# A change to a kernel

A Trainium2 kernel in Tile. Each change is traced through the code before it is run; then its result is given, and at the end why.

## The inputs

From the reference program:

~~~python
D_MODEL = 1024
BATCH = 1
SEQ = 2048
DEPTH = 1
CHUNK = 128
D_MIX = D_MODEL
GA_GROUPS = 4
GA_WIDTH = D_MIX // 4
GA_HEAD = GA_WIDTH // GA_GROUPS
MB_HEADS = 4
MB_WIDTH = 3 * D_MIX // 8
MB_HEAD = MB_WIDTH // MB_HEADS
MB_CONV = 4
SC_HEADS = 6
SC_WIDTH = D_MIX - GA_WIDTH - MB_WIDTH
SC_HEAD = SC_WIDTH // SC_HEADS
EPS = 1e-6
IN_SPLITS = (GA_WIDTH,) * 3 + (MB_WIDTH,) * 5 + (MB_HEADS,) * 2 + (SC_WIDTH,) * 4
D_IN = sum(IN_SPLITS)
kernel_name = "hybrid_gmlp_mlstm_stickbreaking_block"
_first_inputs = setup_inputs
_narrow_inputs = setup_inputs
~~~

The reference program's inputs, by name, type and shape:

~~~text
x: float32 [1, 2048, 1024]
c: float32 [1, 1024]
norm_g: float32 [1, 1024]
w_ada: float32 [1, 1024, 3072]
b_ada: float32 [1, 3072]
w_in: float32 [1, 1024, 4232]
ga_v_norm: float32 [1, 4, 64]
ga_ws: float32 [1, 4, 128, 128]
ga_bs: float32 [1, 4, 128]
mb_conv_w: float32 [1, 4, 768]
mb_conv_b: float32 [1, 768]
mb_b_i: float32 [1, 4]
mb_b_f: float32 [1, 4]
mb_h_norm: float32 [1, 4, 96]
sc_q_norm: float32 [1, 64]
sc_k_norm: float32 [1, 64]
w_out: float32 [1, 1024, 1024]
~~~

## The kernel

This version passes the check below.

~~~python
from contextlib import ExitStack, contextmanager
import concourse.bass as bass
import concourse.tile as tile
from concourse import mybir
from concourse.masks import make_identity
from concourse._compat import with_exitstack
F32 = mybir.dt.float32
F32R = mybir.dt.float32r
BF16 = mybir.dt.bfloat16
AF = mybir.ActivationFunctionType
ALU = mybir.AluOpType
AX = mybir.AxisListType
PSUM = bass.MemoryType.PSUM
DRAM = bass.MemoryType.DRAM
P = 128
SEQ = 2048
NT = SEQ // P
D = 1024
KT = D // P
EPS = 1e-6
BLOCKS = [5, 5, 6]
WMAX = 392
STK = -30
T5 = 6
OFF = dict(au=0, av=256, az=512, bq=768, bk=1152, bv=1536, bo=1920, bz=2304, bi=2688,
           cq=2696, ck=3080, cv=3464, cz=3848)
@with_exitstack
def hybrid_block_kernel(ctx: ExitStack, tc: tile.TileContext, x, c, norm_g, w_ada, b_ada, w_in,
                        ga_v_norm, ga_ws, ga_bs, mb_conv_w, mb_conv_b, mb_b_i, mb_b_f, mb_h_norm,
                        sc_q_norm, sc_k_norm, w_out, out):
    nc = tc.nc
    NBMAX = max(BLOCKS)
    HIGH = [-300]
    const = ctx.enter_context(tc.tile_pool(name="const", bufs=1))
    dram = ctx.enter_context(tc.tile_pool(name="scratch", bufs=1, space=DRAM))
    qkT_d = dram.tile([768, SEQ], F32, name="qkT_d")
    vb_d = dram.tile([SEQ, 4 * 97], F32, name="vb_d")
    gate_d = dram.tile([SEQ, 768], F32, name="gate_d")
    y_d = dram.tile([SEQ, 640], F32, name="y_d")
    ga_d = dram.tile([1, D], F32, name="ga_d")
    yb_d = dram.tile([P, 384], F32, name="yb_d")
    c_d = dram.tile([96, 4 * 97], F32, name="c_d")
    m_d = dram.tile([1, 64 * P], F32, name="m_d")
    k_d = [dram.tile([P, 2, SEQ], F32, name=f"k_d{p}") for p in range(3)]
    v_d = [dram.tile([P, NT, 2, P], F32, name=f"v_d{p}") for p in range(3)]
    ident = const.tile([P, P], F32, name="ident")
    make_identity(nc, ident)
    fold = const.tile([P, 64], F32, name="fold")
    nc.vector.tensor_tensor(fold, ident[:, 0:64], ident[:, 64:128], ALU.add)
    neghalf = const.tile([P, 16], F32, name="neghalf")
    nc.gpsimd.memset(neghalf, -0.5)
    ones_sq = const.tile([P, P], F32, name="ones_sq")
    nc.vector.memset(ones_sq, 1.0)
    ones_row = ones_sq[0:1, :]
    prm = const.tile([P, 36], F32, name="prm")
    wsT = const.tile([P, 4, P], F32, name="wsT")
    vn_bc = const.tile([P, 256], F32, name="vn_bc")
    hn_bc = const.tile([P, 384], F32, name="hn_bc")
    bif_bc = const.tile([P, 2, 4], F32, name="bif_bc")
    c_act = const.tile([P, KT], F32, name="c_act")
    hscale = const.tile([P, D], F32, name="hscale")
    hshift = const.tile([P, D], F32, name="hshift")
    halo = const.tile([P, 6, 3], F32, name="halo")
    nc.gpsimd.memset(halo, 0.0)
    gates = const.tile([P, 2, NT, 4], F32, name="gates")
    gT = const.tile([P, 64], F32, name="gT")
    ex = const.tile([P, 3, 64], F32, name="ex")
    decay = const.tile([P, 64], F32, name="decay")
    R_CW, R_CB, R_BS, R_GQ, R_GK = 0, 24, 30, 34, 35
    ps_ctx = ExitStack()
    pj_ctx = ExitStack()
    pproj = pj_ctx.enter_context(tc.tile_pool(name="pproj", bufs=3, space=PSUM, side="right"))
    pz = ps_ctx.enter_context(tc.tile_pool(name="pz", bufs=2, space=PSUM))
    pat = ps_ctx.enter_context(tc.tile_pool(name="pat", bufs=2, space=PSUM))
    pav = ps_ctx.enter_context(tc.tile_pool(name="pav", bufs=1, space=PSUM))
    lw = ExitStack()
    stg_p = lw.enter_context(tc.tile_pool(name="stg", bufs=2))
    wr_p = lw.enter_context(tc.tile_pool(name="wr", bufs=11))
    rs = ExitStack()
    rp = rs.enter_context(tc.tile_pool(name="rp", bufs=1, side="right"))
    stk = rs.enter_context(tc.tile_pool(name="stk", bufs=2, side="right"))
    tmp = rs.enter_context(tc.tile_pool(name="tmp", bufs=2, side="right"))
    Qst = rp.tile([P, NBMAX, 2, 2, P], F32R, name="Qst")
    @contextmanager
    def prio(off):
        p0 = tc.cur_priority
        tc.cur_priority = p0 + off
        yield
        tc.cur_priority = p0 + (tc.cur_priority - p0 - off)
    def flat(t):
        return t.rearrange("p a t -> p (a t)")
    def t512(name):
        return flat(tmp.tile([P, 4, P], F32, tag="t512", bufs=T5, name=name))
    xtiles = {}
    def load_x(i, j, halves=None):
        if halves is None:
            if j % 4 < 2:
                xt = tmp.tile([P, D], F32, tag="xt", name=f"xt{i}")
            else:
                xt = stk.tile([P, D], F32, tag="aT", bufs=3, name=f"xt{i}")
            nc.sync.dma_start(xt, x[0, i * P:(i + 1) * P, :])
            xtiles[i] = [[xt], None]
        else:
            for hh in range(2):
                nc.sync.dma_start(halves[hh], x[0, i * P:(i + 1) * P, hh * 512:(hh + 1) * 512])
            xtiles[i] = [halves, None]
    def rms_x(i):
        parts = xtiles[i][0]
        ssq = tmp.tile([P, 2], F32, tag="ssq", bufs=6, name=f"ssq{i}")
        for n, xp in enumerate(parts):
            junk = tmp.tile([P, D], BF16, tag="t512", bufs=T5, name=f"junk{i}_{n}")
            nc.scalar.activation(junk[:, :xp.shape[1]], xp, AF.Square, accum_out=ssq[:, n:n + 1])
        s0 = ssq[:, 0:1]
        if len(parts) == 2:
            nc.gpsimd.tensor_tensor(s0, s0, ssq[:, 1:2], ALU.add)
        nc.gpsimd.tensor_scalar(s0, s0, 1.0 / D, EPS, ALU.mult, ALU.add)
        nc.gpsimd.tensor_tensor(s0, s0, neghalf[:, 0:1], ALU.pow)
        xtiles[i][1] = s0
    def x_cols(i, c0, c1):
        parts = xtiles[i][0]
        return parts[0][:, c0:c1] if len(parts) == 1 else parts[c0 // 512][:, c0 % 512:(c1 - 1) % 512 + 1]
    def mod_x(i, c0, c1, eng=None):
        xc = x_cols(i, c0, c1)
        nc.vector.scalar_tensor_tensor(xc, xc, xtiles[i][1], hscale[:, c0:c1], ALU.mult, ALU.mult)
        (eng or nc.gpsimd).tensor_tensor(xc, xc, hshift[:, c0:c1], ALU.add)
    def vg_halves(i):
        return [tmp.tile([P, 2 * NBMAX * 64], F32, tag=tag, bufs=1, name=f"x{i}{tag}")[:, 0:512] for tag in ("va", "gu")]
    def get_x(i, j):
        load_x(i, j % 2)
        rms_x(i)
        for hh in range(len(xtiles[i][0])):
            w = D // len(xtiles[i][0])
            mod_x(i, hh * w, (hh + 1) * w)
    ntag = [0]
    split = {}
    def load_w(src, segs, kp):
        st = stg_p.tile([P, 2, WMAX], F32, tag="st", name=f"st{ntag[0]}_{kp}")
        o = 0
        for c0, w in segs:
            nc.sync.dma_start(st[:, :, o:o + w],
                              src[kp * 256:(kp + 1) * 256, c0:c0 + w].rearrange("(a p) f -> p a f", p=P))
            o += w
        return st
    def weights(src, segs, kps=range(KT // 2), staged=None):
        W = sum(w for _, w in segs)
        tiles = []
        key = segs[0][0]
        made = split.setdefault(key, {})
        for kp in kps:
            if kp * 2 in made:
                for k in (2 * kp, 2 * kp + 1):
                    wt = wr_p.tile([P, 2, WMAX], F32R, tag="wr", name=f"wr{ntag[0]}_{k}")
                    nc.sync.dma_start(wt[:, :, :W].bitcast(F32), made[k])
                    tiles.append(wt)
                continue
            st = staged[kp] if staged else load_w(src, segs, kp)
            for a in range(2):
                wt = wr_p.tile([P, 2, WMAX], F32R, tag="wr", name=f"wr{ntag[0]}_{kp}_{a}")
                nc.scalar.copy(wt[:, 0, :W], st[:, a, :W])
                (nc.vector if a == 0 else nc.gpsimd).tensor_tensor(
                    wt[:, 1, :W], st[:, a, :W], wt[:, 0, :W].bitcast(F32), ALU.subtract)
                made[2 * kp + a] = dram.tile([P, 2, W], F32, name=f"w_d{key}_{2 * kp + a}")
                nc.sync.dma_start(made[2 * kp + a], wt[:, :, :W].bitcast(F32))
                tiles.append(wt)
        ntag[0] += 1
        return tiles
    def c_segs(p):
        segs = [(OFF["cq"] + p * P, P), (OFF["ck"] + p * P, P), (OFF["cv"] + p * P, P)]
        return segs + [(OFF["bi"], 8)] if p == 0 else segs
    ht_p = lw.enter_context(tc.tile_pool(name="ht", bufs=1))
    hT = ht_p.tile([P, 2, KT, NBMAX * P], F32R, name="hT")
    wad_buf = [big[:, hh * 4:hh * 4 + 4, :] for big in
               [rp.tile([P, 8, 512], F32, tag=f"kv{n}", name=f"wad{n}") for n in range(2)] for hh in range(2)]
    rows = tmp.tile([36, P], F32, tag="t512", bufs=T5, name="rows")
    crow = tmp.tile([8, P], F32, tag="t512", bufs=T5, name="crow")
    brow = [stk.tile([P, 512], F32, tag="bb", bufs=4, name=f"brow{n}") for n in range(4)]
    for n in (2, 0, 3, 1):
        nc.gpsimd.memset(brow[n], 0.0)
    g_bc = [stk.tile([P, 512], F32, tag="be", bufs=3, name=f"g_bc{n}") for n in range(2)]
    def ada_load(half):
        for n, c0 in enumerate((1024 + 512 * half, 512 * half)):
            for hh in range(2):
                nc.sync.dma_start(wad_buf[2 * n + hh], w_ada[0, 512 * hh:512 * hh + 512, c0:c0 + 512]
                                  .rearrange("(k p) f -> p k f", p=P))
    def ada(half):
        cs = slice(half * 512, half * 512 + 512)
        for n, c0 in enumerate((1024 + 512 * half, 512 * half)):
            pa = flat(pat.tile([P, 4, P], F32, tag="at", name=f"pada{half}_{n}"))
            acc = brow[c0 // 512]
            w0, w1 = wad_buf[2 * n], wad_buf[2 * n + 1]
            for k in range(6):
                nc.vector.scalar_tensor_tensor(acc, (w0 if k < 4 else w1)[:, k % 4, :], c_act[:, k:k + 1], acc,
                                               ALU.mult, ALU.add)
            for k in (6, 7):
                nc.tensor.matmul(pa, lhsT=c_act[:, k:k + 1].to_broadcast([P, P]), rhs=w1[:, k % 4, :],
                                 start=k == 6, stop=False)
            nc.tensor.matmul(pa, lhsT=ones_sq, rhs=acc, start=False, stop=True)
            if n == 0:
                nc.vector.scalar_tensor_tensor(hscale[:, cs], pa, 1.0, g_bc[half], ALU.add, ALU.mult)
            else:
                nc.scalar.copy(hshift[:, cs], pa)
    nc.sync.dma_start(crow, c.rearrange("o (k p) -> (o k) p", p=P))
    for n in (2, 0, 3, 1):
        nc.sync.dma_start(brow[n][0:1, :], b_ada[:, n * 512:(n + 1) * 512])
    ada_load(0)
    for n in range(2):
        nc.sync.dma_start(g_bc[n], norm_g[:, n * 512:(n + 1) * 512].broadcast_to([P, 512]))
    nc.gpsimd.dma_start(rows[R_CW:R_CW + 24, :], mb_conv_w.rearrange("o t (m p) -> (o t m) p", p=P))
    nc.gpsimd.dma_start(rows[R_CB:R_CB + 6, :], mb_conv_b.rearrange("o (m p) -> (o m) p", p=P))
    nc.gpsimd.dma_start(rows[R_BS:R_BS + 4, :], ga_bs.rearrange("o g p -> (o g) p"))
    for r, gsrc in ((R_GQ, sc_q_norm), (R_GK, sc_k_norm)):
        for hh in range(2):
            nc.gpsimd.dma_start(rows[r:r + 1, hh * 64:(hh + 1) * 64], gsrc)
    pcr = pat.tile([P, 4, P], F32, tag="at", name="pcr")
    nc.tensor.transpose(pcr[:, 0, 0:8], crow, ident[0:8, 0:8])
    sg0 = tmp.tile([P, KT], F32, tag="sg", bufs=1, name="sg0")
    nc.scalar.activation(sg0, pcr[:, 0, 0:8], AF.Sigmoid)
    nc.vector.tensor_tensor(c_act, pcr[:, 0, 0:8], sg0, ALU.mult)
    NB0 = BLOCKS[0]
    staged = {}
    for j in range(NB0):
        halves = None
        if j == 4:
            halves = vg_halves(4)
        elif j == 5:
            halves = [t512(f"x5_{hh}") for hh in range(2)]
        load_x(j, j, halves)
        if j < 2:
            staged[j] = load_w(w_in[0], c_segs(0), j)
    ada(0)
    for j in range(NB0):
        rms_x(j)
        if j == 0:
            wt0 = weights(w_in[0], c_segs(0), range(0, 2), staged)
    ada_load(1)
    pr = pat.tile([P, 4, P], F32, tag="at", name="pr")
    nc.tensor.transpose(pr[:, 0, 0:36], rows, ident[0:36, 0:36])
    nc.vector.tensor_copy(prm, pr[:, 0, 0:36])
    nc.vector.tensor_scalar(prm[:, R_GQ:R_GQ + 1], prm[:, R_GQ:R_GQ + 1], 0.125, None, ALU.mult)
    for j in (2, 3):
        staged[j] = load_w(w_in[0], c_segs(0), j)
    def hT_half(i, j, hh):
        cols = slice(j * P, (j + 1) * P)
        ks = slice(hh * 4, hh * 4 + 4)
        pt = (pat.tile([P, 4, P], F32, tag="at", name=f"pt{i}_{hh}") if i < BLOCKS[0] else
              pproj.tile([P, 512], F32, tag="proj", name=f"pt{i}_{hh}").rearrange("p (k t) -> p k t", k=4))
        for k in range(4):
            kk = hh * 4 + k
            nc.tensor.transpose(pt[:, k, :], x_cols(i, kk * P, (kk + 1) * P), ident)
        nc.scalar.copy(hT[:, 0, ks, cols], pt)
        nc.vector.tensor_tensor(hT[:, 1, ks, cols], pt, hT[:, 0, ks, cols].bitcast(F32), ALU.subtract)
    def proj_tc(ps, wt, j, W, ks=range(KT)):
        cols = slice(j * P, (j + 1) * P)
        for k in ks:
            nc.tensor.matmul(ps, lhsT=hT[:, 0, k, cols], rhs=wt[k][:, 0, :W], start=k == 0, stop=False)
            nc.tensor.matmul(ps, lhsT=hT[:, 0, k, cols], rhs=wt[k][:, 1, :W], start=False, stop=False)
            nc.tensor.matmul(ps, lhsT=hT[:, 1, k, cols], rhs=wt[k][:, 0, :W], start=False, stop=k == KT - 1)
            yield 3 * W / 2.4
    def c_proj(b, t0, nb, p):
        segs = c_segs(p)
        W = sum(w for _, w in segs)
        if t0 > 0:
            T0 = t0 * P
            for s0 in range(0, T0, 512):
                s1 = min(s0 + 512, T0)
                nc.sync.dma_start(Kst[:, :, s0:s1].bitcast(F32), k_d[p][:, :, s0:s1])
                nc.sync.dma_start(Vst[:, s0 // P:s1 // P].bitcast(F32), v_d[p][:, s0 // P:s1 // P])
        with prio(HIGH[0]):
            wt = weights(w_in[0], segs)
        for j in range(nb):
            ps = pproj.tile([P, 512], F32, tag="proj", name=f"pc{p}_{t0 + j}")
            yield from proj_tc(ps[:, :W], wt, j, W)
            nxt = c_evac(b, t0, p, j, ps)
            next(nxt)
            if j > 0:
                run(prev)
            prev = nxt
        run(prev)
    def c_evac(b, t0, p, j, ps):
        i = t0 + j
        if p == 0:
            nc.vector.tensor_tensor(gates[:, :, i, :], ps[:, 384:392].rearrange("p (a h) -> p a h", a=2),
                                    bif_bc, ALU.add)
        sq = tmp.tile([P, 4, 64], F32, tag="sq", bufs=1, name=f"sq{p}_{i}")
        nc.scalar.activation(sq.rearrange("p a d -> p (a d)"), ps[:, 0:256], AF.Square)
        rr = tmp.tile([P, 4], F32, tag="rr", name=f"rr{p}_{i}")
        nc.vector.tensor_reduce(rr, sq, AX.X, ALU.add)
        nc.gpsimd.tensor_scalar(rr, rr, 1.0 / 64, EPS, ALU.mult, ALU.add)
        nc.gpsimd.tensor_tensor(rr, rr, neghalf[:, 0:4], ALU.pow)
        nc.scalar.copy(Vst[:, i, :, 0:64], ps[:, 256:384].rearrange("p (h d) -> p h d", h=2))
        nc.vector.tensor_tensor(Vst[:, i, :, 64:128], ps[:, 256:384].rearrange("p (h d) -> p h d", h=2),
                                Vst[:, i, :, 0:64].bitcast(F32), ALU.subtract)
        qk = tmp.tile([P, 4, 2, 64], F32, tag="t512", bufs=T5, name=f"qk{p}_{i}")
        nc.vector.tensor_tensor(qk, ps[:, 0:256].rearrange("p (a d) -> p a d", a=4).unsqueeze(2)
                                .to_broadcast([P, 4, 2, 64]),
                                rr.unsqueeze(2).unsqueeze(3).to_broadcast([P, 4, 2, 64]), ALU.mult)
        yield
        pt = pat.tile([P, 4, P], F32, tag="at", name=f"pq{p}_{i}")
        for a in range(4):
            nc.tensor.transpose(pt[:, a, :], qk[:, a].rearrange("p r d -> p (r d)"), ident)
        ks = Kst[:, :, i * P:(i + 1) * P]
        gq, gk = prm[:, R_GQ:R_GQ + 1], prm[:, R_GK:R_GK + 1]
        nc.scalar.activation(ks, pt[:, 2:4, :], AF.Copy, scale=gk)
        nc.scalar.activation(Qst[:, j, 0], pt[:, 0:2, :], AF.Copy, scale=gq)
        nc.vector.scalar_tensor_tensor(ks[64:128], pt[64:128, 2:4, :], gk[64:128], ks[64:128].bitcast(F32),
                                       ALU.mult, ALU.subtract)
        nc.vector.scalar_tensor_tensor(Qst[:, j, 1], pt[:, 0:2, :], gq, Qst[:, j, 0].bitcast(F32),
                                       ALU.mult, ALU.subtract)
        if b < len(BLOCKS) - 1:
            nc.sync.dma_start(k_d[p][:, :, i * P:(i + 1) * P], ks.bitcast(F32))
            nc.sync.dma_start(v_d[p][:, i], Vst[:, i].bitcast(F32))
    def stick(p, t0, nb):
        units = []
        for j in range(nb):
            for h in range(2):
                s1 = t0 + j + 1
                while s1 > 0:
                    s0 = (s1 - 1) // 4 * 4
                    units.append((t0 + j, j, h, s0, s1))
                    s1 = s0
        carry = {}
        acc = {}
        outs = {}
        st = {}
        st_count = []
        def front(u):
            i, j, h, s0, s1 = u
            w = (s1 - s0) * P
            nm = f"{p}_{i}_{h}_{s0}"
            z = pz.tile([P, 512], F32, tag="z", name=f"z{nm}")
            kk = Kst[:, h, s0 * P:s1 * P]
            nc.tensor.matmul(z[:, :w], lhsT=Qst[:, j, 0, h, :], rhs=kk, start=True, stop=False)
            nc.tensor.matmul(z[:, :w], lhsT=Qst[:, j, 1, h, :], rhs=kk, start=False, stop=True)
            bb = stk.tile([P, 513], F32, tag="bb", bufs=4, name=f"bb{nm}")
            be = stk.tile([P, 512], F32, tag="be", bufs=3, name=f"be{nm}")
            nc.gpsimd.memset(bb[:, w:w + 1], 1.0)
            nc.scalar.activation(bb[:, :w], z[:, :w], AF.Sigmoid, scale=-1.0)
            nc.scalar.activation(be[:, :w], z[:, :w], AF.Sigmoid)
            if s1 == i + 1:
                nc.gpsimd.affine_select(out=bb[:, w - P:w], in_=bb[:, w - P:w], pattern=[[-1, P]],
                                        compare_op=ALU.is_gt, fill=1.0, base=0, channel_multiplier=1)
                nc.gpsimd.affine_select(out=be[:, w - P:w], in_=be[:, w - P:w], pattern=[[-1, P]],
                                        compare_op=ALU.is_gt, fill=0.0, base=0, channel_multiplier=1)
            rev = bb[:, 0:w + 1][:, ::-1]
            nc.vector.tensor_tensor_scan(rev, rev, rev, carry.get((i, h), 1.0), ALU.mult, ALU.bypass)
            carry[i, h] = bb[:, 0:1]
            eng = nc.gpsimd if len(st_count) % 2 else nc.vector
            st_count.append(0)
            eng.tensor_tensor(be[:, :w], be[:, :w], bb[:, 1:w + 1], ALU.mult)
            st[u] = [be, None]
            return 2 * w / 2.4
        def middle(u):
            i, j, h, s0, s1 = u
            nm = f"{p}_{i}_{h}_{s0}"
            be = st[u][0]
            nb_ = s1 - s0
            at = pat.tile([P, 4, P], F32, tag="at", name=f"at{nm}")
            for s in range(nb_):
                nc.tensor.transpose(at[:, s, :], be[:, s * P:(s + 1) * P], ident)
            aT = stk.tile([P, 4, 2, P], F32R, tag="aT", bufs=3, name=f"aT{nm}")
            nc.scalar.copy(aT[:, :nb_, 0, :], at[:, :nb_, :])
            nc.vector.tensor_tensor(aT[:, :nb_, 1, :], at[:, :nb_, :], aT[:, :nb_, 0, :].bitcast(F32), ALU.subtract)
            st[u][1] = aT
            return nb_ * 109
        def back(u):
            i, j, h, s0, s1 = u
            aT = st.pop(u)[1]
            if s1 == i + 1:
                acc[i, h] = pav.tile([P, 4, P], F32, tag="av", name=f"av{p}_{i}_{h}")[:, 0:2, :]
            av = acc[i, h]
            nb_ = s1 - s0
            for s in range(nb_ - 1, -1, -1):
                nc.tensor.matmul(flat(av), lhsT=Vst[:, s0 + s, h, :], rhs=flat(aT[:, s]),
                                 start=(s0 + s == i), stop=(s0 + s == 0))
            if s0 == 0:
                t1 = stk.tile([P, P], F32, tag="avs", name=f"avs{p}_{i}_{h}")
                nc.scalar.copy(t1, av[:, 1, :])
                t2 = stk.tile([P, P], F32, tag="avt", name=f"avt{p}_{i}_{h}")
                nc.vector.tensor_tensor(t2, av[:, 0, :], t1, ALU.add)
                outs[i, h] = t2
            return nb_ * 109
        def fin(u):
            i, j, h, s0, s1 = u
            if s0 != 0 or h != 1:
                return 0
            py = flat(pat.tile([P, 4, P], F32, tag="at", name=f"py{p}_{i}"))
            for hh in range(2):
                nc.tensor.matmul(py[:, hh * 64:(hh + 1) * 64], lhsT=outs.pop((i, hh)), rhs=fold, start=True, stop=True)
            yc = stk.tile([P, P], F32, tag="yc", bufs=1, name=f"yc{p}_{i}")
            nc.scalar.copy(yc, py[:, 0:P])
            nc.sync.dma_start(y_d[i * P:(i + 1) * P, 256 + p * P:256 + (p + 1) * P], yc)
            return 430
        N = len(units)
        for n in range(N + 3):
            for lag, fn in ((0, front), (1, middle), (2, back), (3, fin)):
                if 0 <= n - lag < N:
                    yield fn(units[n - lag])
    def stick_cost(t0, nb):
        return sum(2 * ((i + 1) * (2 * P / 2.4 + 218) + 215) for i in range(t0, t0 + nb))
    def bqk_proj(t0, nb, half):
        with prio(HIGH[0]):
            wt = weights(w_in[0], [(OFF["bq"] + half * 384, 384)])
        n = nb * P // 2
        for mm in range(3):
            m = half * 3 + mm
            for q in range(2):
                ps = pproj.tile([P, 512], F32, tag="proj", name=f"pb{m}_{t0}_{q}")
                mc = slice(mm * P, (mm + 1) * P)
                tcs = slice(q * n, (q + 1) * n)
                for k in range(KT):
                    nc.tensor.matmul(ps[:, :n], lhsT=wt[k][:, 0, mc], rhs=hT[:, 0, k, tcs], start=k == 0, stop=False)
                    nc.tensor.matmul(ps[:, :n], lhsT=wt[k][:, 0, mc], rhs=hT[:, 1, k, tcs], start=False, stop=False)
                    nc.tensor.matmul(ps[:, :n], lhsT=wt[k][:, 1, mc], rhs=hT[:, 0, k, tcs], start=False,
                                     stop=k == KT - 1)
                    yield 3 * n / 2.4
                xb = tmp.tile([P, 64 * NBMAX + 3], F32, tag="xb", name=f"xb{m}_{t0}_{q}")
                nc.gpsimd.tensor_copy(xb[:, 0:3], halo[:, m, :])
                nc.scalar.copy(xb[:, 3:3 + n], ps[:, :n])
                nc.gpsimd.tensor_copy(halo[:, m, :], xb[:, n:n + 3])
                acc = t512(f"acc{m}_{t0}_{q}")
                nc.scalar.activation(acc[:, :n], ps[:, :n], AF.Identity, scale=prm[:, R_CW + 18 + m:R_CW + 19 + m],
                                     bias=prm[:, R_CB + m:R_CB + m + 1])
                for tap in range(3):
                    cw = prm[:, R_CW + tap * 6 + m:R_CW + tap * 6 + m + 1]
                    nc.vector.scalar_tensor_tensor(acc[:, :n], xb[:, tap:tap + n], cw, acc[:, :n], ALU.mult, ALU.add)
                sg = t512(f"sgc{m}_{t0}_{q}")
                nc.scalar.activation(sg[:, :n], acc[:, :n], AF.Sigmoid)
                nc.vector.scalar_tensor_tensor(acc[:, :n], acc[:, :n], 1.0 if m < 3 else 96.0 ** -0.5, sg[:, :n],
                                               ALU.mult, ALU.mult)
                nc.sync.dma_start(qkT_d[m * P:(m + 1) * P, t0 * P + q * n:t0 * P + (q + 1) * n], acc[:, :n])
    def bv_proj(t0, nb):
        with prio(HIGH[0]):
            wt = weights(w_in[0], [(OFF["bv"], 384)])
        for j in range(nb):
            i = t0 + j
            ps = pproj.tile([P, 512], F32, tag="proj", name=f"pv{i}")
            yield from proj_tc(ps[:, :384], wt, j, 384)
            vb = t512(f"vb{i}")
            vv = vb[:, 0:388].rearrange("p (h e) -> p h e", h=4)
            nc.gpsimd.memset(vv[:, :, 96:97], 1.0)
            nc.scalar.copy(vv[:, :, 0:96], ps[:, :384].rearrange("p (h e) -> p h e", h=4))
            nc.sync.dma_start(vb_d[i * P:(i + 1) * P, :], vb[:, 0:388])
    def bg_proj(t0, nb, half):
        c0 = half * 192
        with prio(HIGH[0]):
            wt = weights(w_in[0], [(OFF["bo"] + c0, 192), (OFF["bz"] + c0, 192)])
        for j in range(nb):
            i = t0 + j
            ps = pproj.tile([P, 512], F32, tag="proj", name=f"pg{half}_{i}")
            yield from proj_tc(ps[:, :384], wt, j, 384)
            sg = t512(f"sgg{half}_{i}")
            nc.scalar.activation(sg[:, 0:384], ps[:, 0:384], AF.Sigmoid)
            g = t512(f"gg{half}_{i}")
            nc.vector.tensor_tensor(g[:, 0:192], ps[:, 192:384], sg[:, 192:384], ALU.mult)
            nc.gpsimd.tensor_tensor(sg[:, 0:192], sg[:, 0:192], hn_bc[:, c0:c0 + 192], ALU.mult)
            nc.gpsimd.tensor_tensor(g[:, 0:192], g[:, 0:192], sg[:, 0:192], ALU.mult)
            nc.sync.dma_start(gate_d[i * P:(i + 1) * P, c0:c0 + 192], g[:, 0:192])
    def cz_proj(t0, nb):
        with prio(HIGH[0]):
            wt = weights(w_in[0], [(OFF["cz"], 384)])
        for j in range(nb):
            i = t0 + j
            ps = pproj.tile([P, 512], F32, tag="proj", name=f"pcz{i}")
            yield from proj_tc(ps[:, :384], wt, j, 384)
            sg = t512(f"sgz{i}")
            nc.scalar.activation(sg[:, 0:384], ps[:, 0:384], AF.Sigmoid)
            nc.vector.tensor_tensor(sg[:, 0:384], ps[:, 0:384], sg[:, 0:384], ALU.mult)
            nc.sync.dma_start(gate_d[i * P:(i + 1) * P, 384:768], sg[:, 0:384])
    def a_proj(t0, nb, p):
        with prio(HIGH[0]):
            wt = weights(w_in[0], [(OFF["au"] + p * P, P), (OFF["av"] + p * P, P), (OFF["az"] + p * P, P)])
        va = tmp.tile([P, 2, NBMAX, 64], F32, tag="va", bufs=1, name=f"va{p}_{t0}")
        gu = tmp.tile([P, 2, NBMAX, 64], F32, tag="gu", bufs=1, name=f"gu{p}_{t0}")
        for j in range(nb):
            i = t0 + j
            ps = pproj.tile([P, 512], F32, tag="proj", name=f"pa{p}_{i}")
            yield from proj_tc(ps[:, :384], wt, j, 384)
            t1 = t512(f"ta{p}_{i}")
            t2 = t512(f"tb{p}_{i}")
            nc.scalar.activation(t1[:, 0:256], ps[:, 0:256], AF.Square)
            nc.vector.tensor_scalar(t1[:, 0:256], t1[:, 0:256], 0.044715, 1.0, ALU.mult, ALU.add)
            nc.vector.tensor_tensor(t1[:, 0:256], ps[:, 0:256], t1[:, 0:256], ALU.mult)
            nc.scalar.activation(t1[:, 0:256], t1[:, 0:256], AF.Sigmoid, scale=1.5957691216057308)
            nc.scalar.activation(t1[:, 256:384], ps[:, 256:384], AF.Sigmoid)
            nc.vector.tensor_tensor(t2[:, 0:384], ps[:, 0:384], t1[:, 0:384], ALU.mult)
            nc.gpsimd.tensor_tensor(gu[:, :, j, :], t2[:, 0:128].rearrange("p (g d) -> p g d", g=2),
                                    t2[:, 256:384].rearrange("p (g d) -> p g d", g=2), ALU.mult)
            nc.scalar.activation(t1[:, 0:128], t2[:, 128:256], AF.Square)
            rr = tmp.tile([P, 2], F32, tag="rra", name=f"rra{p}_{i}")
            nc.vector.tensor_reduce(rr, t1[:, 0:128].rearrange("p (g d) -> p g d", g=2), AX.X, ALU.add)
            nc.gpsimd.tensor_scalar(rr, rr, 1.0 / 64, EPS, ALU.mult, ALU.add)
            nc.gpsimd.tensor_tensor(rr, rr, neghalf[:, 0:2], ALU.pow)
            for g in range(2):
                nc.vector.scalar_tensor_tensor(va[:, g, j, :], t2[:, 128 + g * 64:192 + g * 64], rr[:, g:g + 1],
                                               vn_bc[:, p * P + g * 64:p * P + g * 64 + 64], ALU.mult, ALU.mult)
        for g in range(2):
            n = nb * 64
            psp = flat(pat.tile([P, 4, P], F32, tag="at", name=f"psp{p}_{t0}_{g}"))
            nc.tensor.matmul(psp[:, :n], lhsT=wsT[:, 2 * p + g, :], rhs=va[:, g, 0:nb, :].rearrange("p j d -> p (j d)"),
                             start=True, stop=True)
            bs = prm[:, R_BS + 2 * p + g:R_BS + 2 * p + g + 1]
            gg = gu[:, g, 0:nb, :].rearrange("p j d -> p (j d)")
            nc.vector.scalar_tensor_tensor(gg, psp[:, :n], bs, gg, ALU.add, ALU.mult)
            c0 = (2 * p + g) * 64
            nc.sync.dma_start(y_d[t0 * P:(t0 + nb) * P, c0:c0 + 64].rearrange("(j p) d -> p j d", p=P),
                              gu[:, g, 0:nb, :])
    def gating():
        big = tmp.tile([P, D], F32, tag="xt", name="g_all")
        slot = [0]
        def t_(tag, shape=None):
            if shape is not None:
                return tmp.tile(shape, F32, tag=tag, bufs=1, name=tag)
            slot[0] += 1
            return big[0:64, (slot[0] - 1) * P:slot[0] * P]
        pg = flat(pat.tile([P, 4, P], F32, tag="at", name="pgate"))
        nc.tensor.transpose(pg[0:64, 0:128], gates[:, 0].rearrange("p i h -> p (i h)"), ident)
        nc.tensor.transpose(pg[0:64, 128:256], gates[:, 1].rearrange("p i h -> p (i h)"), ident)
        iT, fT = t_("g_i"), t_("g_f")
        nc.vector.tensor_copy(iT, pg[0:64, 0:128])
        nc.vector.tensor_copy(fT, pg[0:64, 128:256])
        e, u, r = t_("g_e"), t_("g_u"), t_("g_r")
        nc.scalar.activation(e, fT, AF.Abs)
        nc.scalar.activation(e, e, AF.Exp, scale=-1.0)
        nc.vector.tensor_scalar(u, e, 1.0, None, ALU.add)
        nc.vector.tensor_scalar(r, u, -1.0, None, ALU.add)
        nc.vector.tensor_tensor(e, e, r, ALU.subtract)
        nc.vector.reciprocal(r, u)
        nc.vector.tensor_tensor(e, e, r, ALU.mult)
        nc.scalar.activation(u, u, AF.Ln)
        nc.vector.tensor_tensor(u, u, e, ALU.add)
        nc.vector.scalar_tensor_tensor(fT, fT, 0.0, u, ALU.min, ALU.subtract)
        bc_, g, cg = t_("g_b"), t_("g_g"), t_("g_c")
        nc.vector.tensor_tensor_scan(bc_, fT, fT, 0.0, ALU.add, ALU.bypass)
        nc.vector.tensor_tensor(g, iT, bc_, ALU.subtract)
        nc.vector.tensor_tensor_scan(cg, g, g, -3.0e38, ALU.max, ALU.bypass)
        yield 0
        pr2 = flat(pat.tile([P, 4, P], F32, tag="at", name="pgrow"))
        nc.tensor.transpose(pr2[0:1, 0:64], bc_[:, 127:128], ident[0:64, 0:64])
        nc.tensor.transpose(pr2[0:1, 64:128], cg[:, 127:128], ident[0:64, 0:64])
        row = t512("g_row")[0:1, 0:320].rearrange("p (a r) -> p a r", a=5)
        nc.vector.tensor_copy(row[:, 0:2, :].rearrange("p a r -> p (a r)"), pr2[0:1, 0:128])
        for h in range(4):
            nc.vector.tensor_tensor_scan(row[:, 2, h::4], row[:, 1, h::4], row[:, 0, h::4], 0.0, ALU.max, ALU.add)
        nc.vector.memset(row[:, 3, 0:4], 0.0)
        nc.vector.tensor_copy(row[:, 3, 4:64], row[:, 2, 0:60])
        nc.vector.tensor_tensor(row[:, 4, :], row[:, 3, :], row[:, 1, :], ALU.max)
        nc.vector.tensor_tensor(row[:, 2, :], row[:, 3, :], row[:, 4, :], ALU.subtract)
        nc.scalar.activation(row[:, 2, :], row[:, 2, :], AF.Exp)
        yield 0
        pc = flat(pat.tile([P, 4, P], F32, tag="at", name="pgcol"))
        nc.tensor.matmul(pc[0:64, 0:1], lhsT=row[:, 3, :], rhs=ones_row[:, 0:1], start=True, stop=True)
        nc.tensor.matmul(pc[0:64, 1:2], lhsT=row[:, 4, :], rhs=ones_row[:, 0:1], start=True, stop=True)
        nc.tensor.matmul(pc[:, 64:128], lhsT=ones_row, rhs=row[:, 2, :], start=True, stop=True)
        col = t_("g_col", [64, 2])
        nc.vector.tensor_copy(col, pc[0:64, 0:2])
        nc.vector.tensor_copy(decay, pc[:, 64:128])
        M, wi, fl, ws = cg, iT, fT, u
        nc.vector.tensor_scalar(M, cg, col[:, 0:1], None, ALU.max)
        nc.sync.dma_start(m_d.rearrange("o (r t) -> (o r) t", t=P), M)
        nc.vector.tensor_scalar(wi, M, col[:, 0:1], -1.0, ALU.subtract, ALU.mult)
        nc.vector.scalar_tensor_tensor(fl, bc_, -1.0, M, ALU.mult, ALU.subtract)
        nc.vector.tensor_scalar(ws, g, col[:, 1:2], None, ALU.subtract)
        yield 0
        pe = flat(pat.tile([P, 4, P], F32, tag="at", name="pgex"))
        for n, a in enumerate((g, wi, fl, ws)):
            nc.tensor.transpose(pe[:, n * 64:(n + 1) * 64], a, ident[0:64, 0:64])
        nc.vector.tensor_copy(gT, pe[:, 0:64])
        nc.scalar.activation(ex.rearrange("p a r -> p (a r)"), pe[:, 64:256], AF.Exp)
    def bc4(ap, n):
        return ap.unsqueeze(2).to_broadcast([ap.shape[0], 4, n])
    def intra_weights(i, wT):
        nc.sync.dma_start(wT.rearrange("p h t -> p (h t)"), m_d[:, i * 512:(i + 1) * 512].broadcast_to([P, 512]))
        nc.gpsimd.affine_select(out=wT, in_=wT, pattern=[[0, 4], [1, P]], compare_op=ALU.is_ge,
                                fill=1.0e30, base=0, channel_multiplier=-1)
        for h in range(4):
            nc.scalar.activation(wT[:, h, :], wT[:, h, :], AF.Exp, scale=-1.0, bias=gT[:, 4 * i + h:4 * i + h + 1])
    def scores(s, qk2, pT, wT):
        for h in range(4):
            nc.tensor.matmul(s[:, h, :], lhsT=qk2[:, 4 + h, :], rhs=qk2[:, h, :], start=True, stop=True)
        nc.vector.tensor_tensor(pT, s, wT, ALU.mult)
    def weighted_k(i, kps, qk2, kw):
        for h in range(4):
            nc.tensor.transpose(kps[:, h, 0:96], qk2[:, 4 + h, :], ident[0:96, 0:96])
        nc.vector.tensor_tensor(kw, kps[:, :, 0:96], bc4(ex[:, 2, 4 * i:4 * i + 4], 96), ALU.mult)
    def normed(i, nd, sm, hh, sq, ss, g, dst):
        nc.vector.scalar_tensor_tensor(sm, nd[:, :, 96], -1.0, ex[:, 1, 4 * i:4 * i + 4], ALU.mult, ALU.max)
        nc.vector.tensor_tensor(sm, sm, nd[:, :, 96], ALU.max)
        nc.vector.reciprocal(sm, sm)
        nc.vector.tensor_tensor(hh, nd[:, :, 0:96], bc4(sm, 96), ALU.mult)
        nc.scalar.activation(sq, hh, AF.Square)
        nc.vector.tensor_reduce(ss, sq, AX.X, ALU.add)
        nc.gpsimd.tensor_scalar(ss, ss, 1.0 / 96, EPS, ALU.mult, ALU.add)
        nc.gpsimd.tensor_tensor(ss, ss, neghalf[:, 0:4], ALU.pow)
        nc.vector.tensor_tensor(hh, hh, bc4(ss, 96), ALU.mult)
        nc.gpsimd.tensor_tensor(dst, hh.rearrange("p h e -> p (h e)"), g, ALU.mult)
    def first_chunk():
        big = [tmp.tile([P, D], F32, tag="xt", name=f"m0_{n}") for n in range(2)]
        vg = [tmp.tile([P, 2 * NBMAX * 64], F32, tag=tag, bufs=1, name=f"m0{tag}") for tag in ("va", "gu")]
        qk2 = big[0][0:96, :].rearrange("p (a t) -> p a t", a=8)
        wT = big[1][:, 0:512].rearrange("p (h t) -> p h t", h=4)
        pT = big[1][:, 512:1024].rearrange("p (h t) -> p h t", h=4)
        vb = vg[0][:, 0:388].rearrange("p (h e) -> p h e", h=4)
        kw = vg[1][:, 0:384].rearrange("p (h e) -> p h e", h=4)
        nc.sync.dma_start(qk2, qkT_d[:, 0:P].rearrange("(a d) t -> d a t", d=96))
        nc.sync.dma_start(vb.rearrange("p h e -> p (h e)"), vb_d[0:P, :])
        nc.sync.dma_start(vg[1][:, 384:768], gate_d[0:P, 0:384])
        intra_weights(0, wT)
        yield 0
        def at(name):
            return pat.tile([P, 4, P], F32, tag="at", name=name)
        scores(at("m0s"), qk2, pT, wT)
        yield 0
        weighted_k(0, at("m0k"), qk2, kw)
        yield 0
        nps = at("m0n")
        for h in range(4):
            nc.tensor.matmul(nps[:, h, 0:97], lhsT=pT[:, h, :], rhs=vb[:, h, :], start=True, stop=True)
        nd = t512("m0nd")[:, 0:388].rearrange("p (h e) -> p h e", h=4)
        nc.vector.tensor_copy(nd, nps[:, :, 0:97])
        yield 0
        cps = at("m0c")
        for h in range(4):
            nc.tensor.matmul(cps[0:96, h, 0:97], lhsT=kw[:, h, :], rhs=vb[:, h, :], start=True, stop=True)
        C0 = t512("m0C")[0:96, 0:388]
        nc.vector.tensor_copy(C0.rearrange("p (h e) -> p h e", h=4), cps[0:96, :, 0:97])
        nc.sync.dma_start(c_d, C0)
        yield 0
        hh = big[1][:, 0:384].rearrange("p (h e) -> p h e", h=4)
        sq = big[1][:, 512:896].rearrange("p (h e) -> p h e", h=4)
        sm = tmp.tile([P, 2, 4], F32, tag="m0sm", bufs=1, name="m0sm")
        yb = vg[0][:, 0:384]
        normed(0, nd, sm[:, 0, :], hh, sq, sm[:, 1, :], vg[1][:, 384:768], yb)
        nc.sync.dma_start(yb_d, yb)
    def gate_gemv():
        acc = tmp.tile([P, D], F32, tag="xt", name="gacc")
        for n in range(2):
            cs = slice(n * 512, (n + 1) * 512)
            for k in range(KT):
                st = stg_p.tile([P, 2, WMAX], F32, tag="st", name=f"stgate{n}_{k}").rearrange("p a f -> p (a f)")
                nc.sync.dma_start(st[:, 0:512], w_ada[0, k * P:(k + 1) * P, 2048 + n * 512:2560 + n * 512])
                if k == 0:
                    nc.vector.tensor_scalar(acc[:, cs], st[:, 0:512], c_act[:, 0:1], None, ALU.mult)
                else:
                    nc.vector.scalar_tensor_tensor(acc[:, cs], st[:, 0:512], c_act[:, k:k + 1], acc[:, cs],
                                                   ALU.mult, ALU.add)
                yield 0
            pg = pproj.tile([P, 512], F32, tag="proj", name=f"pgt{n}")
            nc.tensor.matmul(pg[0:1, :], lhsT=ones_sq[:, 0:1], rhs=acc[:, cs], start=True, stop=True)
            gr = t512(f"gate{n}")
            nc.sync.dma_start(gr[0:1, :], b_ada[:, 2048 + n * 512:2560 + n * 512])
            nc.vector.tensor_tensor(gr[0:1, :], pg[0:1, :], gr[0:1, :], ALU.add)
            nc.sync.dma_start(ga_d[:, cs], gr[0:1, :])
            yield 860
    def run(g):
        for _ in g:
            pass
    def chain(*gens):
        for g in gens:
            yield from g
    def mix(a, n, g):
        for m, c in enumerate(a):
            yield c
            if m % n == n - 1:
                yield next(g, 0)
        yield from g
    def interleave(main, main_cost, side, side_cost):
        done = 0.0
        used = 0.0
        while True:
            with prio(STK):
                c = next(main, None)
            if c is None:
                break
            done += c
            while side is not None and used < done / main_cost * side_cost:
                c2 = next(side, None)
                if c2 is None:
                    side = None
                    break
                used += c2
        if side is not None:
            run(side)
    W0 = sum(w for _, w in c_segs(0))
    ps0 = []
    def mod_half(j, hh):
        mod_x(j, hh * 512, hh * 512 + 512, nc.vector if j % 2 == 0 else None)
        hT_half(j, j, hh)
    mod_half(0, 0)
    for j in range(NB0):
        if j + 1 < NB0:
            mod_half(j + 1, 0)
        if j < 3:
            ps = pproj.tile([P, 512], F32, tag="proj", name=f"pc0_{j}")
        elif j < 5:
            ps = pz.tile([P, 512], F32, tag="z", name=f"pc0_{j}")
        else:
            ps = flat(pav.tile([P, 4, P], F32, tag="av", name=f"pc0_{j}"))
        ps0.append(ps)
        run(proj_tc(ps[:, :W0], wt0, j, W0, range(0, 4)))
    ada(1)
    wt0 += weights(w_in[0], c_segs(0), range(2, 4), staged)
    nc.sync.dma_start(vn_bc, ga_v_norm.rearrange("o g d -> o (g d)").broadcast_to([P, 256]))
    nc.sync.dma_start(hn_bc, mb_h_norm.rearrange("o g d -> o (g d)").broadcast_to([P, 384]))
    nc.sync.dma_start(bif_bc[:, 0, :], mb_b_i.broadcast_to([P, 4]))
    nc.sync.dma_start(bif_bc[:, 1, :], mb_b_f.broadcast_to([P, 4]))
    wsl = tmp.tile([P, 4, P], F32, tag="t512", bufs=T5, name="wsl")
    nc.sync.dma_start(wsl, ga_ws[0].rearrange("g t s -> t g s"))
    pw = pat.tile([P, 4, P], F32, tag="at", name="pw")
    for g in range(4):
        nc.tensor.transpose(pw[:, g, :], wsl[:, g, :], ident)
    nc.vector.tensor_copy(wsT, pw)
    nc.gpsimd.affine_select(out=wsT, in_=wsT, pattern=[[0, 4], [1, P]], compare_op=ALU.is_ge,
                            fill=0.0, base=0, channel_multiplier=-1)
    Kst = rp.tile([P, 2, SEQ], F32R, tag="kv0", name="Kst")
    Vst = rp.tile([P, NT, 2, P], F32R, tag="kv1", name="Vst")
    mod_half(0, 1)
    ev = []
    for j in range(NB0):
        if j + 1 < NB0:
            mod_half(j + 1, 1)
        run(proj_tc(ps0[j][:, :W0], wt0, j, W0, range(4, 8)))
        ev.append(c_evac(0, 0, 0, j, ps0[j]))
        next(ev[j])
        if j > 0:
            run(ev[j - 1])
    run(ev[-1])
    t0 = 0
    for b, nb in enumerate(BLOCKS):
        last = b == len(BLOCKS) - 1
        chunk = nb * KT * 3 * 384 / 2.4
        HIGH[0] = 0 if b == 0 else -4000
        fillers = [
            (chain(bqk_proj(t0, nb, 0), bqk_proj(t0, nb, 1), bg_proj(t0, nb, 0)), 3),
            (chain(bg_proj(t0, nb, 1), cz_proj(t0, nb), a_proj(t0, nb, 0)), 3),
            (a_proj(t0, nb, 1), 1),
        ]
        if b == 1:
            fillers[0] = (mix(fillers[0][0], 8, gate_gemv()), 3)
        if last:
            fillers[0] = (mix(fillers[0][0], 36, gating()), 3)
            fillers[1] = (mix(fillers[1][0], 14, first_chunk()), 3)
        for p in range(3):
            if p > 0:
                run(c_proj(b, t0, nb, p))
            if b == 0 and p == 0:
                HIGH[0] = -400
            if p == 2 and not last:
                get_x(t0 + nb, 0)
                get_x(t0 + nb + 1, 1)
            interleave(stick(p, t0, nb), stick_cost(t0, nb), fillers[p][0], fillers[p][1] * chunk)
        tail = bv_proj(t0, nb)
        if last:
            run(tail)
        else:
            t1, n1 = t0 + nb, BLOCKS[b + 1]
            for m, _ in enumerate(chain(tail, c_proj(b + 1, t1, n1, 0))):
                j = m // KT - 1
                if 0 <= j < n1 and m % KT in (1, 5):
                    if m % KT == 1 and j + 2 < n1:
                        get_x(t1 + j + 2, j + 2)
                    hT_half(t1 + j, j, m % KT // 4)
        t0 += nb
    rs.close()
    lw.close()
    ps_ctx.close()
    pj_ctx.close()
    ld = ctx.enter_context(tc.tile_pool(name="ld", bufs=2))
    wk = ctx.enter_context(tc.tile_pool(name="wk", bufs=2, side="right"))
    wo_p = ctx.enter_context(tc.tile_pool(name="wo", bufs=1, side="right"))
    psS = ctx.enter_context(tc.tile_pool(name="psS", bufs=1, space=PSUM, side="right"))
    psN = ctx.enter_context(tc.tile_pool(name="psN", bufs=1, space=PSUM, side="right"))
    psK = ctx.enter_context(tc.tile_pool(name="psK", bufs=1, space=PSUM, side="right"))
    wo = [wo_p.tile([P, 2, D], F32R, tag=f"wo{k}", name=f"wo{k}") for k in range(KT)]
    wst = [ld.tile([P, 2, D], F32, tag=f"wst{kp}", bufs=1, name=f"wst{kp}") for kp in range(KT // 2)]
    def split_wo(k, n):
        cs = slice(n * 512, (n + 1) * 512)
        src = wst[k // 2][:, k % 2, cs]
        nc.scalar.copy(wo[k][:, 0, cs], src)
        (nc.gpsimd if k % 2 else nc.vector).tensor_tensor(wo[k][:, 1, cs], src, wo[k][:, 0, cs].bitcast(F32),
                                                          ALU.subtract)
    nds = {}
    loaded = {}
    yTs = {}
    def load(i):
        rws = slice(i * P, (i + 1) * P)
        qk2 = vb = None
        if i > 0:
            qk2 = ld.tile([96, 8, P], F32, tag="qk2", name=f"qk2_{i}")
            nc.sync.dma_start(qk2, qkT_d[:, rws].rearrange("(a d) t -> d a t", d=96))
            vb = ld.tile([P, 4, 97], F32, tag="vb", name=f"vbl{i}")
            nc.sync.dma_start(vb.rearrange("p h e -> p (h e)"), vb_d[rws, :])
        gt = ld.tile([P, 768], F32, tag="gt", name=f"gt{i}")
        if i == 0:
            nc.sync.dma_start(gt[:, 384:768], gate_d[rws, 384:768])
        else:
            nc.sync.dma_start(gt, gate_d[rws, :])
        y = ld.tile([P, D], F32, tag="y", name=f"y{i}")
        nc.sync.dma_start(y[:, 0:256], y_d[rws, 0:256])
        if i == 0:
            nc.sync.dma_start(y[:, 256:640], yb_d)
        nc.sync.dma_start(y[:, 640:1024], y_d[rws, 256:640])
        xt = ld.tile([P, D], F32, tag="x", name=f"xo{i}")
        nc.sync.dma_start(xt, x[0, rws, :])
        loaded[i] = qk2, vb, gt, y, xt
    def mlstm(i):
        qk2, vb = loaded[i][0:2]
        Cp = CT[0]
        wT = wk.tile([P, 4, P], F32, tag="wT", name=f"wT{i}")
        intra_weights(i, wT)
        pT = wk.tile([P, 4, P], F32, tag="pT", bufs=1, name=f"pT{i}")
        scores(psS.tile([P, 4, P], F32, tag="s", name=f"s{i}"), qk2, pT, wT)
        yield
        if i < NT - 1:
            kw = wk.tile([P, 4, 96], F32, tag="kw", bufs=1, name=f"kw{i}")
            weighted_k(i, psK.tile([P, 4, P], F32, tag="k", name=f"k{i}"), qk2, kw)
            yield
        ips = psI.tile([P, 4, P], F32, tag="i", name=f"i{i}")
        for h in range(4):
            nc.tensor.matmul(ips[:, h, 0:97], lhsT=qk2[:, h, :], rhs=Cp[:, h, :], start=True, stop=True)
        nd = wk.tile([P, 4, 97], F32, tag="nd", name=f"nd{i}")
        nc.vector.tensor_tensor(nd, ips[:, :, 0:97], bc4(ex[:, 0, 4 * i:4 * i + 4], 97), ALU.mult)
        yield
        nps = psN.tile([P, 4, P], F32, tag="n", name=f"n{i}")
        for h in range(4):
            nc.tensor.matmul(nps[:, h, 0:97], lhsT=pT[:, h, :], rhs=vb[:, h, :], start=True, stop=True)
        nc.vector.tensor_tensor(nd, nps[:, :, 0:97], nd, ALU.add)
        nds[i] = nd
        if i < NT - 1:
            yield
            cps = psK.tile([P, 4, P], F32, tag="k", name=f"c{i}")
            for h in range(4):
                nc.tensor.matmul(cps[0:96, h, 0:97], lhsT=kw[:, h, :], rhs=vb[:, h, :], start=True, stop=True)
            Cn = wk.tile([96, 4, 97], F32, tag="C", name=f"C{i}")
            nc.gpsimd.tensor_tensor(Cn, Cp, bc4(decay[0:96, 4 * i:4 * i + 4], 97), ALU.mult)
            nc.vector.tensor_tensor(Cn, cps[0:96, :, 0:97], Cn, ALU.add)
            CT[0] = Cn
    def mixed(i):
        gt, y, xt = loaded[i][2:]
        nc.gpsimd.tensor_tensor(y[:, 640:1024], y[:, 640:1024], gt[:, 384:768], ALU.mult)
        if i > 0:
            hh = wkb.tile([P, 4, 96], F32, tag="hh", name=f"hh{i}")
            sq = wkb.tile([P, 4, 96], F32, tag="sq", name=f"sqo{i}")
            sm = wkb.tile([P, 2, 4], F32, tag="sm", name=f"sm{i}")
            normed(i, nds.pop(i), sm[:, 0, :], hh, sq, sm[:, 1, :], gt[:, 0:384], y[:, 256:640])
    def turned(i):
        y = loaded[i][3]
        yT = wkb.tile([P, 2, KT, P], F32R, tag="yT", name=f"yT{i}")
        yTs[i] = yT
        for hf in (0, 1):
            pt = psT.tile([P, 4, P], F32, tag="t", name=f"pty{i}_{hf}")
            for k in range(4):
                kk = hf * 4 + k
                nc.tensor.transpose(pt[:, k, :], y[:, kk * P:(kk + 1) * P], ident)
            nc.scalar.copy(yT[:, 0, hf * 4:hf * 4 + 4, :], pt)
            nc.vector.tensor_tensor(yT[:, 1, hf * 4:hf * 4 + 4, :], pt, yT[:, 0, hf * 4:hf * 4 + 4, :].bitcast(F32),
                                    ALU.subtract)
            yield
    def out_proj(i, ns=range(2)):
        yT, xt = yTs[i], loaded[i][4]
        for n in ns:
            cs = slice(n * 512, (n + 1) * 512)
            po = psO.tile([P, 512], F32, tag="o", name=f"po{i}_{n}")
            for k in range(KT):
                nc.tensor.matmul(po, lhsT=yT[:, 0, k, :], rhs=wo[k][:, 0, cs], start=k == 0, stop=False)
                nc.tensor.matmul(po, lhsT=yT[:, 0, k, :], rhs=wo[k][:, 1, cs], start=False, stop=False)
                nc.tensor.matmul(po, lhsT=yT[:, 1, k, :], rhs=wo[k][:, 0, cs], start=False, stop=k == KT - 1)
                if k == KT - 1:
                    o = wkb.tile([P, 512], F32, tag="o", name=f"o{i}_{n}")
                    parts = 1 if i < NT - 1 or n == 0 else 2
                    for q in range(parts):
                        w = 512 // parts
                        oc = slice(q * w, (q + 1) * w)
                        gc = slice(n * 512 + q * w, n * 512 + (q + 1) * w)
                        nc.vector.tensor_tensor(o[:, oc], po[:, oc], gate_bc[:, gc], ALU.mult)
                        (nc.gpsimd if i < NT - 1 else nc.vector).tensor_tensor(o[:, oc], o[:, oc], xt[:, gc], ALU.add)
                        nc.sync.dma_start(out[0, i * P:(i + 1) * P, gc], o[:, oc])
                yield
    def chunk_ahead(i):
        yield from mlstm(i)
        mixed(i)
        yield
        yield from turned(i)
    def weave(main, side, at):
        for m, _ in enumerate(main):
            if m in at:
                next(side, None)
        run(side)
    for kp in range(KT // 2):
        if kp == 1:
            load(0)
        nc.sync.dma_start(wst[kp], w_out[0, kp * 256:(kp + 1) * 256, :].rearrange("(a p) f -> p a f", p=P))
    load(1)
    C0 = wk.tile([96, 4, 97], F32, tag="C", name="C0")
    nc.sync.dma_start(C0.rearrange("p h e -> p (h e)"), c_d)
    CT = [C0]
    wkb = ctx.enter_context(tc.tile_pool(name="wkb", bufs=2, side="right"))
    psO = ctx.enter_context(tc.tile_pool(name="psO", bufs=2, space=PSUM))
    psT = ctx.enter_context(tc.tile_pool(name="psT", bufs=2, space=PSUM))
    psI = ctx.enter_context(tc.tile_pool(name="psI", bufs=1, space=PSUM))
    mixed(0)
    run(turned(0))
    for k in range(KT):
        split_wo(k, 0)
    gate_bc = wkb.tile([P, D], F32, tag="gate", bufs=1, name="gate_bc")
    nc.sync.dma_start(gate_bc, ga_d.broadcast_to([P, D]))
    run(out_proj(0, [0]))
    for k in range(KT):
        split_wo(k, 1)
    ahead = chunk_ahead(1)
    for _ in range(6):
        next(ahead)
    run(out_proj(0, [1]))
    run(ahead)
    for i in range(1, NT):
        if i + 1 < NT:
            load(i + 1)
            weave(out_proj(i), chunk_ahead(i + 1), (0, 2, 4, 6, 8, 10, 13, 15))
        else:
            run(out_proj(i))
_INS = ["x", "c", "norm_g", "w_ada", "b_ada", "w_in", "ga_v_norm", "ga_ws", "ga_bs", "mb_conv_w", "mb_conv_b",
        "mb_b_i", "mb_b_f", "mb_h_norm", "sc_q_norm", "sc_k_norm", "w_out"]
_OUTS = [((1, 2048, 1024), "float32")]
def kernel(**inputs):
    import numpy as _np
    import concourse.bacc as _bacc
    import concourse.tile as _tile
    from concourse import mybir as _mybir
    from concourse.bass_utils import run_bass_kernel_spmd as _run
    nc = _bacc.Bacc("TRN2", target_bir_lowering=False, num_devices=1)
    arrays, args = {}, []
    for name in _INS:
        a = _np.ascontiguousarray(inputs[name])
        arrays[f"in_{name}_dram"] = a
        args.append(nc.dram_tensor(f"in_{name}_dram", a.shape, _mybir.dt.from_np(a.dtype), kind="ExternalInput").ap())
    for i, (shape, dtype) in enumerate(_OUTS):
        dt = _mybir.dt.from_np(_np.dtype(dtype))
        args.append(nc.dram_tensor(f"out_{i}_dram", shape, dt, kind="ExternalOutput").ap())
    with _tile.TileContext(nc, schedule_with_timeline_sim=True) as tc:
        hybrid_block_kernel(tc, *args)
    r = _run(nc, [arrays], core_ids=[0])
    return r.results[0]["out_0_dram"]
~~~

## The check

Each version is built for the chip and then run in the instruction-level simulator with its race detector on. The run must end, and the outputs must be finite and agree with the reference within bounds. A version can fail by a data race, a semaphore race, a deadlock, NaN or inf, wrong values, a read of memory that it has not written, or a refusal by the build. The simulator fills memory that was never written with NaN and refuses most reads of bytes that still belong to an earlier tile. Tile gives a tile its slot at its first write; tiles of one tag take their slots in the order in which the code first writes them, while other ready work may be reordered; a deadlock over slots is found when the kernel is built.

## Change 1, to the kernel above

~~~diff
--- before.py
+++ after.py
@@ -663,7 +663,7 @@
             if m % n == n - 1:
                 yield next(g, 0)
         yield from g
-    def interleave(main, main_cost, side, side_cost):
+    def interleave(main, main_cost, side, side_cost, more=False):
         done = 0.0
         used = 0.0
         while True:
@@ -678,7 +678,7 @@
                     side = None
                     break
                 used += c2
-        if side is not None:
+        if side is not None and not more:
             run(side)
     W0 = sum(w for _, w in c_segs(0))
     ps0 = []
@@ -737,8 +737,10 @@
         if b == 1:
             fillers[0] = (mix(fillers[0][0], 8, gate_gemv()), 3)
         if last:
-            fillers[0] = (mix(fillers[0][0], 36, gating()), 3)
-            fillers[1] = (mix(fillers[1][0], 14, first_chunk()), 3)
+            side = chain(mix(chain(bqk_proj(t0, nb, 0), bqk_proj(t0, nb, 1), bg_proj(t0, nb, 0)), 36, gating()),
+                         mix(chain(bg_proj(t0, nb, 1), cz_proj(t0, nb), a_proj(t0, nb, 0)), 14, first_chunk()),
+                         a_proj(t0, nb, 1), bv_proj(t0, nb))
+            fillers = [(side, 8 / 3)] * 3
         for p in range(3):
             if p > 0:
                 run(c_proj(b, t0, nb, p))
@@ -747,11 +749,9 @@
             if p == 2 and not last:
                 get_x(t0 + nb, 0)
                 get_x(t0 + nb + 1, 1)
-            interleave(stick(p, t0, nb), stick_cost(t0, nb), fillers[p][0], fillers[p][1] * chunk)
-        tail = bv_proj(t0, nb)
-        if last:
-            run(tail)
-        else:
+            interleave(stick(p, t0, nb), stick_cost(t0, nb), fillers[p][0], fillers[p][1] * chunk, last and p < 2)
+        if not last:
+            tail = bv_proj(t0, nb)
             t1, n1 = t0 + nb, BLOCKS[b + 1]
             for m, _ in enumerate(chain(tail, c_proj(b + 1, t1, n1, 0))):
                 j = m // KT - 1
~~~

### Trace

1. The diff in order.
 - `interleave` gains `more=False`. It touches no buffer itself.
 - `if side is not None and not more: run(side)`: with `more` true, an unfinished filler stays suspended at its last `yield`.
 - In the last block the fillers become one generator `side` (two `mix` pieces, `a_proj(t0, nb, 1)`, `bv_proj`), used three times with weight 8/3. It touches tags `wr` (11 slots), `proj` (3 PSUM slots), `t512` (6 slots), `xt`, `va`, `gu`.
 - The call passes `last and p < 2`.
 - The `bv_proj` tail is now created only for blocks that are not last; the last block has it inside `side`.

2. Is every piece still traced once in the last block? `fillers = [(side, 8 / 3)] * 3` holds the same generator three times, and the p=2 call has `more` false, so `run(side)` drains the rest. The order inside the chain is the old order: bqk, bqk, bg0, bg1, cz, a0, a1, bv. All DRAM writers come before `rs.close()`. If an inner `next(side, None)` exhausted it early, later calls would return None at once. No work is lost.

3. Does `first_chunk` still read written bytes? It reads `qkT_d`, `vb_d[0:P]` and `gate_d[0:P]`, all chunk 0 and written in block 0, and `m_d`, `gT` and `ex` from `gating`. `gating` runs to its end inside the first `mix`, through `yield from g` or its fourth step at m=143, and the second `mix` comes later in the chain. The `gates` for i=10..15 are written by `c_proj(2, 10, 6, 0)` in the previous block's tail. This closes.

4. Where does the first suspension fall? In the last block t0=10, nb=6. `chunk = nb * KT * 3 * 384 / 2.4` = 6*8*3*384/2.4 = 23040, so the budget per phase is 8/3 of it = 61440. `stick_cost` per i is 2*((i+1)*(106.67+218)+215). The yields of `stick` give, per column block, 106.67 from front, 109 from middle and 109 from back, and 430 from `fin` once per i. The sums agree, so at the end of `stick(0, ...)` `done` equals `main_cost` up to rounding, and side has spent about 61440.
 `bqk_proj`: n=384, 3*384/2.4=480 per yield, 3*2*8=48 yields = 23040. Two halves use 46080. The remainder of 15360 is 32 yields of 480 in `bg_proj(t0, nb, 0)`, that is j=0..3 of 6 at 8 yields each. The gating steps add 0. Rounding can move the stop by one yield, to 32 or 33. The suspension is inside the first `bg_proj`, with j=4 and j=5 still untraced.

5. What is held there? `wt = weights(...)` of bg half 0 holds 8 `wr` tiles, which the matmuls of j=4 and j=5 will read. At 32 yields `pg0_13` has all its matmuls, but its evacuation (`nc.scalar.activation(sg[:, 0:384], ...)`) follows the `yield from` and is not yet traced, so it holds one of 3 `proj` slots. `gating` has done three steps (m=35, 71, 107). Its `g_row` is not read afterwards, and its `xt` tile is tied up harmlessly, since c_proj uses no `xt`.

6. What does the code trace next? p=1 runs `run(c_proj(b, t0, nb, 1))`. Its `weights` takes the `made` branch: 8 new `wr` tiles, each first written by `nc.sync.dma_start(wt[:, :, :W].bitcast(F32), made[k])`. Of 11 slots, 8 belong to bg's weights, so 3 are free once earlier sets retire. Can the fourth c_proj tile get a slot? It needs the oldest bg tile released. A release depends on all accessors of the tile, and those now include the matmuls of j=4 and j=5, which are traced after the whole of `c_proj` and only while `stick(1, ...)` runs.

7. Could those matmuls be moved ahead, since ready work may be reordered? They write `pg0_14` and `pg0_15`, tiles of tag `proj`. Tiles of one tag are first written in code order, and c_proj's six tiles `pc1_10` to `pc1_15` are written earlier. So `pg0_14` cannot take a slot until `pc1_15` has been started.

8. Can all six c_proj tiles be started? Each begins with `proj_tc` at k=0, which needs only wt[0], so `pc1_10` and `pc1_11` may start in the two free slots. `pc1_10` stops at k=3 for lack of wt[3]. `pc1_12` needs a slot from `pg0_13` or from a finished c_proj tile. Even if `pg0_13` were freed, that makes three c_proj tiles in three slots, none of which can finish, and `pc1_13` waits. In addition `pg0_13`'s evacuation writes `sgg0_13`, tag `t512`, after the `qk1_*` tiles of `c_evac` in code order, and those need finished `pc1` tiles, so even that slot is stuck.

9. Does a one-yield drift open the cycle? At 33 yields `pg0_13` is evacuated and `pg0_14` holds a slot with k=0 done. `pg0_14`'s other matmuls could then run, but `pg0_15` is still after the six `pc1` tiles and still reads all 8 bg weight tiles. The cycle remains. The `prio(HIGH[0])` of -4000 on the weight loads moves when they are considered; it makes no slots.

10. Did the old code avoid this? There `run(side)` drained the filler before each `c_proj`, so every reader of the previous weights was traced before the next set, and the 11 slots sufficed. The new code removes that.

11. The second suspension (budget 122880 in total, about 5.33 chunks) would fall inside `a_proj` half 0 at j=1 or j=2, with its own 8 weights held across `c_proj(..., 2)`. It is the same shape and later.

12. Weighing: the data flow in DRAM and the order of the pieces hold. The certain fault is the slot cycle: c_proj weights wait for bg weights, whose last readers wait for `proj` tiles ordered behind c_proj's own. It rests on slot counts and code order, not on timing, and should show while the schedule is built. No earlier failure was found. The forecast is a deadlock over slots.

Verdict before the run: it deadlocks (chance of passing: 4 in 100).

### Result

The version deadlocked.

~~~text
DeadlockException: Deadlock detected!
Tile wr27_3_10779 (needed by I-10780, InstDMACopy from kernel.py::153) is waiting for a slot of tag 'wr' of pool 'wr' (bufs=11); all of that tag's slots are held by wr26_0_10380, wr26_1_10382, wr26_2_10384, wr26_3_10386, wr26_4_10388, wr26_5_10390, wr26_6_10392, wr26_7_10394, wr27_0_10773, wr27_1_10775, wr27_2_10777.
Tile m0_1_11468 (needed by I-11474, InstDMACopy from kernel.py::572) is waiting for a slot of tag 'xt' of pool 'tmp' (bufs=2); all of that tag's slots are held by g_all_9517, m0_0_11467.
Tile bb1_10_1_4_11178 (needed by I-11180, InstMemset from kernel.py::336) is waiting for a slot of tag 'bb' of pool 'stk' (bufs=4); all of that tag's slots are held by bb1_10_0_0_11104, bb1_10_0_4_11081, bb1_10_0_8_11056, bb1_10_1_8_11135.
Tile pc1_12_10868 (needed by I-10869, InstMatmult from kernel.py::255) is waiting for a slot of tag 'proj' of pool 'pproj' (bufs=3); all of that tag's slots are held by pc1_10_10789, pc1_11_10824, pg0_13_10694.
If the tiles on a line above must be live at the same time, raise bufs= for their tag or give some of them another tag.
  line 938, in kernel: with _tile.TileContext(nc, schedule_with_timeline_sim=True) as tc:
~~~

## Trying a fix

Steps 5 to 8 found it: `wr27_3` waits while `wr26_0` to `wr26_7` hold eight of 11 slots, and `pc1_12` waits behind `pc1_10`, `pc1_11` and `pg0_13`. The filler must pause only between projections; `not more` permits a pause inside one.

~~~diff
--- before.py
+++ after.py
@@ -658,4 +658,8 @@
         for g in gens:
             yield from g
+    def pieces(*gens):
+        for g in gens:
+            yield from g
+            yield -1
     def mix(a, n, g):
         for m, c in enumerate(a):
@@ -679,5 +683,8 @@
                     break
                 used += c2
-        if side is not None and not more:
+        if side is not None and more:
+            while next(side, -1) >= 0:
+                pass
+        elif side is not None:
             run(side)
     W0 = sum(w for _, w in c_segs(0))
@@ -738,7 +745,7 @@
             fillers[0] = (mix(fillers[0][0], 8, gate_gemv()), 3)
         if last:
-            side = chain(mix(chain(bqk_proj(t0, nb, 0), bqk_proj(t0, nb, 1), bg_proj(t0, nb, 0)), 36, gating()),
-                         mix(chain(bg_proj(t0, nb, 1), cz_proj(t0, nb), a_proj(t0, nb, 0)), 14, first_chunk()),
-                         a_proj(t0, nb, 1), bv_proj(t0, nb))
+            side = pieces(mix(pieces(bqk_proj(t0, nb, 0), bqk_proj(t0, nb, 1), bg_proj(t0, nb, 0)), 36, gating()),
+                          mix(pieces(bg_proj(t0, nb, 1), cz_proj(t0, nb), a_proj(t0, nb, 0)), 14, first_chunk()),
+                          a_proj(t0, nb, 1), bv_proj(t0, nb))
             fillers = [(side, 8 / 3)] * 3
         for p in range(3):
~~~

At -1 every reader and evacuation of the current projection is traced and the next weights are not. The pauses fall after `bg_proj` half 0 and after `a_proj` half 0, so 11 `wr` slots serve each `c_proj`. `gating` ends at m=143 and `first_chunk` at m=83, before `a_proj` writes `va`. No buffer grows. The new overlap is `bv_proj` beside `stick(2, ...)`, using the same tags as other fillers. The remaining risk is a changed schedule, judged small. Chance of passing: 91 in 100.

The patched version passed the check.

The run confirms that the slot cycle is gone and that `bv_proj` may run beside `stick(2, ...)`; the patched version was not run on a chip. The patch cures the fault. It gives up the even thirds: by the costs, the first two pauses again follow three projections each, so no projection is carried across `c_proj`. The weight 8/3, the shared `side` and the moved `bv_proj` stay.

## Why change 1 failed

The deciding rule is the task's, that tiles of one tag are first written in code order, together with step 6's: a slot is freed only after all accessors of its tile. Before the change, `run(side)` drained each filler before the next `c_proj`, so every reader of one weight set was traced ahead of the next set, and 11 slots were enough.

On a chip. The build stops while the instructions are being ordered, so no program exists and nothing reaches a chip.

The trace in hindsight. The forecast was right. Steps 4 to 8 decided it. Step 5's "tied up harmlessly, since c_proj uses no `xt`" holds for the cycle: `g_all` and `m0_0` do hold both `xt` slots and `m0_1` is among the waiting tiles, but the rest of `gating`, which would release `g_all`, is traced after `c_proj`, so that wait is likely downstream of the `wr` cycle. The patched version changes nothing in the `xt` tiles and passed. Step 9's doubt, 32 or 33 yields, is settled by `pg0_13` still holding its slot. The ordering of the instructions stopped before the second suspension in step 11 could matter, so the run does not test that step.

To carry over. When a change leaves a generator suspended across another stage that uses the same tags, count the slots its live tiles keep, and check whether their last readers need tiles ordered after that stage's own.
